# A change to a kernel

A Trainium2 kernel in raw Bass. Each change is traced through the code before it is run; then its result is given, and at the end why.

## The inputs

From the reference program:

~~~python
D_MODEL = 1024
BATCH = 1
SEQ = 2048
DEPTH = 1
D_MIX = D_MODEL
D_HYENA = D_MIX // 2
D_POOL = D_MIX - D_HYENA
HYENA_ORDER = 2
SHORT_CONV = 3
FILTER_EMB = 33
FILTER_HIDDEN = 64
FILTER_INNER = 2
DECAY_TARGET = 1e-2
FAST_DECAY_PCT = 0.3
SLOW_DECAY_PCT = 1.5
POOL_WINDOWS = (2, 4, 8, 16)
N_POOL_GROUPS = len(POOL_WINDOWS)
POOL_GROUP = D_POOL // N_POOL_GROUPS
D_HY_STREAMS = (HYENA_ORDER + 1) * D_HYENA
D_IN_PROJ = D_HY_STREAMS + D_HYENA + 2 * D_POOL
DEEPNORM_ALPHA = (2.0 * DEPTH) ** 0.25
DEEPNORM_BETA = (8.0 * DEPTH) ** -0.25
LN_EPS = 1e-5
kernel_name = "hybrid_hyena_pool_adaln_deepnorm_encoder"
_drawn_inputs = setup_inputs
def setup_inputs(seed: int = 0) -> dict:
    key = jax.random.key(seed)
    ks = jax.random.split(key, 21)
    f32 = jnp.float32
    def nrm(k, shape, scale):
        return jax.random.normal(k, shape, f32) * scale
    n = DEPTH
    return {
        "x": nrm(ks[0], (BATCH, SEQ, D_MODEL), 1.0),
        "c": nrm(ks[1], (BATCH, D_MODEL), 1.0),
        "w_ada": nrm(ks[2], (n, D_MODEL, 3 * D_MODEL), 0.5 * D_MODEL ** -0.5),
        "b_ada": nrm(ks[3], (n, 3 * D_MODEL), 0.02),
        "w_in": nrm(ks[4], (n, D_MODEL, D_IN_PROJ), D_MODEL ** -0.5),
        "b_in": nrm(ks[5], (n, D_IN_PROJ), 0.02),
        "conv_w": nrm(ks[6], (n, SHORT_CONV, D_HY_STREAMS), SHORT_CONV ** -0.5),
        "conv_b": nrm(ks[7], (n, D_HY_STREAMS), 0.02),
        "filt_w1": nrm(ks[8], (n, FILTER_EMB, FILTER_HIDDEN), FILTER_EMB ** -0.5),
        "filt_b1": nrm(ks[9], (n, FILTER_HIDDEN), 0.1),
        "filt_w_inner": nrm(ks[10], (n, FILTER_INNER, FILTER_HIDDEN, FILTER_HIDDEN), FILTER_HIDDEN ** -0.5),
        "filt_b_inner": nrm(ks[11], (n, FILTER_INNER, FILTER_HIDDEN), 0.1),
        "filt_w_out": nrm(ks[12], (n, FILTER_HIDDEN, HYENA_ORDER * 2 * D_HYENA),
                          FILTER_HIDDEN ** -0.5 * (SEQ / 8.0) ** -0.5),
        "filt_freq": 1.0 + nrm(ks[13], (n, FILTER_HIDDEN), 0.1),
        "hyena_bias": nrm(ks[14], (n, HYENA_ORDER, D_HYENA), 1.0),
        "pool_w": nrm(ks[15], (n, N_POOL_GROUPS, POOL_GROUP, POOL_GROUP), POOL_GROUP ** -0.5),
        "pool_scale": 1.0 + nrm(ks[16], (n, D_POOL), 0.1),
        "w_out": nrm(ks[17], (n, D_MIX, D_MODEL), D_MIX ** -0.5 * DEEPNORM_BETA),
        "b_out": nrm(ks[18], (n, D_MODEL), 0.02),
        "ln_g": 1.0 + nrm(ks[19], (n, D_MODEL), 0.05),
        "ln_b": nrm(ks[20], (n, D_MODEL), 0.02),
    }
def setup_inputs(seed=0):
    import zlib
    import numpy as np
    out = dict(_drawn_inputs(seed))
    spreads = {}
    factors = {'b_in': 3.832, 'pool_scale': 8.0, 'b_out': 8.0, 'ln_b': 2.95}
    for name, (base, spread) in spreads.items():
        noise = np.random.default_rng([zlib.crc32(name.encode()), seed]).standard_normal(out[name].shape)
        drawn = base * np.exp(spread * noise) if base else spread * noise
        out[name] = jnp.asarray(drawn.astype(out[name].dtype))
    for name, factor in factors.items():
        out[name] = (out[name] * factor).astype(out[name].dtype)
    return out
~~~

## The kernel

This version passes the check below. Parts that the changes do not touch are left out, as marked.

~~~python
from contextlib import ExitStack
import math
import numpy as np
import concourse.bass as bass
from concourse import mybir
F32 = mybir.dt.float32
F32R = mybir.dt.float32r
ALU = mybir.AluOpType
ACT = mybir.ActivationFunctionType
P = 128
D = 1024
L = 2048
DH = 512
NF = 2 * L
KT = D // P
PROJ = 3 * DH + DH + 2 * DH
EMB, HID = 33, 64
GS = L // P
GF = NF // P
NU = 16
CH = 512
# ... lines 22 to 24 left out
PAD = 8
# ... lines 26 to 29 left out
def _hilo(a, axis):
    hi = _round12(a)
    lo = _round12(np.asarray(a, np.float64) - hi)
    return np.ascontiguousarray(np.stack([hi, lo], axis=axis))
def shape_tables():
    tau = 2 * np.pi
    def row(slot, t1, t2):
        q = slot // 2
        ang = tau * ((q * (64 * t1 + t2)) % NF) / NF
        v = np.where(slot % 2 == 0, np.cos(ang), -np.sin(ang))
        return np.where(slot == 0, 1.0, np.where(slot == 1, 1.0 - 2.0 * (t1 % 2), v))
    p = np.arange(P)
    t1, j = p % 32, p // 32
    slot, jo = p // 2, p % 2
    g = np.arange(GS)[:, None, None]
# ... lines 45 to 51 stand in the diff
        back[:, :, jj, :] = (np.where(mine, parts[0], 0.0) * (2.0 / NF)).transpose(0, 2, 1)
    iw1 = _hilo(back, 3)
    n = np.arange(64)
    ang = tau * ((n[:, None] * n[None, :]) % 64) / 64
    c, s = np.cos(ang), np.sin(ang)
    gen = np.block([[c, -s], [s, c]])
    k = np.arange(32)
    a0 = tau * ((n[:, None] * k) % 64) / 64
    a32 = tau * ((n[:, None] * (32 + 64 * k)) % NF) / NF
    first = np.zeros((P, P))
    first[0:64, 0:32], first[0:64, 64:96] = np.cos(a0), -np.sin(a0)
    first[0:64, 64] = 1.0 - 2.0 * (n % 2)
    first[64:128, 32:64], first[64:128, 96:128] = np.cos(a32), -np.sin(a32)
    first_inv = first.T.copy()
    first_inv[0] *= 0.5
# ... lines 67 to 75 stand in the diff
        for i in range(2):
            out[at_row, i, :] = mats[i]
        return out
    def backward(mats):
        out = np.zeros((P, 2, P))
        for i in range(2):
            out[:, i, at_row] = mats[i]
        return out
    f32 = np.float32
    t = np.linspace(0.0, 1.0, L, dtype=f32)[:, None]
    bands = (EMB - 1) // 2
    w = f32(2.0 * math.pi / L) * np.arange(L, dtype=f32)[:, None]
    f = np.linspace(1e-4, bands - 1, bands, dtype=f32)[None, :]
    fw = (f * w).astype(np.float64)
    z = np.concatenate([t, np.cos(fw), -np.sin(fw)], axis=-1).astype(f32)
# ... lines 91 to 99 stand in the diff
        for i in range(h):
            edge[gi, 0, i] = win / (i + h)
        for i in range(h - 1):
            edge[gi, 1, PAD - 1 - i] = win / (1 + i + h)
    return {
        "t_w1f": w1f, "t_w1s": w1s, "t_iw1": iw1,
        "t_kgen": _hilo(of_filter(gen), 1), "t_kfirst": _hilo(of_filter(first), 1),
        "t_fwd": _hilo(forward((first, gen)), 2), "t_inv": _hilo(backward((first_inv, gen.T)), 2),
        "t_z": np.ascontiguousarray(z2), "t_decay": np.ascontiguousarray(dec),
# ... lines 109 to 115 stand in the diff
    nc.tensor.matmul(out, w[0], m[1], start=False, stop=False, skip_group_check=True)
    return nc.tensor.matmul(out, w[1], m[0], start=False, stop=stop, skip_group_check=True)
def f32(ap):
    return ap.bitcast(F32)
def plain(eng, sem, value):
    eng.wait_ge(sem, value)
def after(eng, sem, count):
    if not (isinstance(count, int) and count <= 0):
        eng.wait_ge(sem, count)
U = 4
# ... lines 126 to 149 left out
class Scope:
    def __init__(self, nc, tag):
        self.nc, self.tag, self.ctx, self.semaphores = nc, tag, ExitStack(), []
# ... lines 153 to 159 left out
    def sb(self, name, shape, dt=F32):
        return self.ctx.enter_context(self.nc.sbuf_tensor(f"{self.tag}_{name}", shape, dt))
    def ps(self, name, shape):
        return self.ctx.enter_context(self.nc.psum_tensor(f"{self.tag}_{name}", shape, F32))
    def sem(self, name):
        self.semaphores.append(self.nc.alloc_semaphore(f"{self.tag}_{name}"))
        return self.semaphores[-1]
    def sems(self, name, n=2):
# ... lines 168 to 280 stand in the diff
                dve.wait_ge(w_in[k], 16)
                if k == 0:
                    dve.wait_ge(silu_done, 1)
                    nc.vector.tensor_scalar(acc[:, :], wa[:, 0, 0:2 * D], c_silu[:, 0:1], None,
                                            ALU.mult).then_inc(acc_done, 1)
                else:
                    dve.wait_ge(acc_done, k)
# ... lines 288 to 301 stand in the diff
                        nc.vector.scalar_tensor_tensor(out=arg[:, a, :], in0=turn[:, a, :], scalar=-c,
                                                       in1=arg[:, a, :], op0=ALU.mult, op1=ALU.add).then_inc(step, 1)
                        n += 1
# ... lines 305 to 332 stand in the diff
                    nc.scalar.activation(turn[:, a, :], arg[:, a, :], ACT.Copy, scale=1.0 / (2 * math.pi),
                                         bias=MAGIC).then_inc(turn_done[a], 1)
                    act.wait_ge(turn_done[a], 2 * layer + 1)
                    nc.scalar.activation(turn[:, a, :], turn[:, a, :], ACT.Copy, bias=-MAGIC).then_inc(turn_done[a], 1)
# ... lines 337 to 350 stand in the diff
            if 0 <= n - lag < units:
                step(n - lag)
def pair_rows(seq, u):
# ... lines 354 to 373 stand in the diff
        block = s.block()
# ... lines 375 to 445 stand in the diff
                dve.wait_ge(hi_done[r3], n // 3 + 1)
                if n >= 3:
                    dve.wait_ge(s1_done[(n - 3) % 2], (n - 3) // 2 + 1)
                nc.vector.tensor_tensor(klo[r3][:, :, :], kf[r3][:, :, :], f32(khi[r3][:, :, :]),
                                        ALU.subtract).then_inc(lo_done[r3], 1)
            staggered(N, (window, 0), (low, 1))
        @block.scalar
        def _(act):
            def high(n):
                r3 = n % 3
                act.wait_ge(k_done[r3], n // 3 + 1)
                if n >= 3:
                    act.wait_ge(s1_done[(n - 3) % 2], (n - 3) // 2 + 1)
                nc.scalar.activation(khi[r3][:, :, :], kf[r3][:, :, :], ACT.Copy).then_inc(hi_done[r3], 1)
            def evac(n):
                act.wait_ge(s1_done[n % 2], n // 2 + 1)
                after(act, stored[n % 4], 16 * (n // 4))
                nc.scalar.activation(xo[n % 4][:, :, :], s1_ps[n % 2][:, :, :], ACT.Copy).then_inc(evac_done[n % 2], 1)
            staggered(N, (high, 0), (evac, 3))
TILES = (0, 1, 2, 3, 16, 20, 17, 21, 18, 22, 19, 23, 4, 5, 6, 7, 8, 12, 9, 13, 10, 14, 11, 15)
# ... lines 466 to 473 left out
class Steps:
    def __init__(self, lo, hi, first, tables):
        self.lo, self.hi = lo, hi
        self.chunk, self.out, self.post, self.turn = ({g - first + lo: x for g, x in table.items()} for table in tables)
    def due(self, table, step, lag=0):
        return table.get(step - lag) if step < self.hi else None
def plan_steps(*stages):
    spans, at, first = [], [], 0
# ... lines 482 to 490 left out
    turn = {g + 1: q // 4 for g, q in post.items() if q % 4 == 3 and TILES[q // 4] < 8}
    assert len(post) == len(at) and max(post) < first
    return [Steps(*span, (chunk, out, post, turn)) for span in spans]
class Projection:
    def __init__(self, nc, t, s):
# ... lines 496 to 501 left out
        self.row = s.sb("row", [P, L + 2 * PAD])
        self.cv = s.sb("cv", [P, L])
        self.side = s.sb("side", [P, 2, CH])
# ... lines 505 to 511 left out
        self.w_in, self.consts, self.pad_set, self.eye_in = s.sem("w_in"), s.sem("consts"), s.sem("pad_set"), s.sem("eye_in")
        self.conv_step, self.row_used = s.sem("conv_step"), s.sem("row_used")
        self.whi_done, self.wlo_done, self.prj_done, self.bank_read = (
            s.sems(n) for n in ("whi_done", "wlo_done", "prj_done", "bank_read"))
    def load_consts(self, sp):
        t = self.t
        with self.nc.allow_non_contiguous_dma(reason="columns of small vectors"):
# ... lines 519 to 543 left out
    def half_chunk(self, pe, q, half):
        n, c, b, bank = q // 4, q % 4, q // 4 % 2, q % 2
# ... lines 546 to 549 left out
        cols = slice(c * CH, (c + 1) * CH)
        for k in range(4 * half, 4 * half + 4):
            mm = mm3(self.nc, self.pp[bank][:, :], (self.whi[b][:, k, :], self.wlo[b][:, k, :]),
# ... lines 553 to 559 left out
    def to_row(self, act, q):
# ... lines 561 to 565 left out
        self.nc.scalar.activation(self.row[:, PAD + c * CH:PAD + (c + 1) * CH], self.pp[q % 2][:, :], ACT.Identity,
                                  bias=self.b_in[:, col:col + 1]).then_inc(self.bank_read[q % 2], 1)
# ... lines 568 to 573 left out
    def conv(self, dve, q):
# ... lines 575 to 577 left out
        rows = [self.row[:, PAD - 1 + i + c * CH:PAD - 1 + i + (c + 1) * CH] for i in range(3)]
# ... lines 579 to 588 left out
class Turned:
    def __init__(self, nc, s, pj, px, first, base):
        self.nc, self.pj, self.first, self.base = nc, pj, first, base
        self.st = [pj.side[:, b, :].rearrange("p (g c) -> p g c", g=4) for b in range(2)]
        self.px = px
        self.tr_done, self.tr_read, self.st_stored = (s.sems(n) for n in ("tr_done", "tr_read", "st_stored"))
# ... lines 595 to 599 left out
    def turn(self, pe, n, part):
        i = n - self.first
        j, use = part % 2, 2 * i + part // 2
# ... lines 603 to 606 left out
        src = self.pj.cv[:, :].rearrange("p (q g) -> p g q", g=GS)
# ... lines 608 to 611 left out
        j, use = part % 2, 2 * (n - self.first) + part // 2
# ... lines 613 to 615 left out
    def store(self, sp, vx, n, part):
        i = n - self.first
        j, use = part % 2, 2 * i + part // 2
        sp.wait_ge(self.tr_read[j], use + 1)
        col = P * (self.base + i)
        sp.dma_start(vx[:, 4 * part:4 * part + 4, col:col + P], self.st[j][:, :, :]).then_inc(self.st_stored[j], 16)
# ... lines 622 to 625 left out
    def __init__(self, nc, s, pj, first, base):
        self.nc, self.pj, self.first, self.base = nc, pj, first, base
        self.sg = pj.side
        self.gated = s.sems("gated")
        self.stored = s.sems("stored_c", 4)
# ... lines 631 to 650 left out
        cols = slice(c * CH, (c + 1) * CH)
        self.nc.vector.tensor_tensor(self.pj.cv[:, cols], self.pj.cv[:, cols], self.sg[:, c % 2, :],
                                     ALU.mult).then_inc(self.gated[c % 2], 1)
    def store(self, sp, dst, q):
        c = q % 4
        sp.wait_ge(self.gated[c % 2], 2 * self.pair(q) + c // 2 + 1)
        cols = slice(c * CH, (c + 1) * CH)
        sp.dma_start(dst[self.base + self.pair(q), :, cols], self.pj.cv[:, cols]).then_inc(self.stored[c], 16)
# ... lines 659 to 671 left out
    def __init__(self, nc, s, pj, first, base):
        super().__init__(nc, s, pj, first, base)
        self.lv = s.sb("lv", [P, 2, CH + 2 * PAD])
        self.p = s.sb("pooled", [P, CH])
        self.phl = s.sb("phl", [P, 2, CH], F32R)
        self.pw = s.sb("pw", [P, 4, P])
        self.pwhl = s.sb("pwhl", [P, 2, 4, P], F32R)
        self.px = [s.ps(f"px{b}", [P, CH]) for b in range(2)]
        self.pw_in, self.pwhi_done, self.pwlo_done, self.pool_step, self.phi_done, self.plo_done, self.mix_done, self.mixed = (
            s.sem(n) for n in ("pw_in", "pwhi_done", "pwlo_done", "pool_step", "phi_done", "plo_done", "mix_done", "mixed"))
    def index(self, q):
        return 4 * self.pair(q) + q % 4
    def load(self, sp):
        src = self.pj.t["pool_w"][0, :, :, :].rearrange("g c d -> c g d")
        sp.dma_start(self.pw[:, :, :], src).then_inc(self.pw_in, 16)
# ... lines 687 to 703 left out
        row, step = self.pj.row, self.steps(q)
        self.pj.row_ready(dve, q)
        src, at0, n, k = row, PAD + c * CH - h, 1, 0
# ... lines 707 to 770 left out
        ps = [s.ps(f"ps{b}", [P, 2, CH]) for b in range(2)]
        tabs_in, copied, hi_done, lo_done = s.sem("tabs_in"), s.sem("copied"), s.sem("hi_done"), s.sem("lo_done")
        xt_in, u_done, uhi_done, ulo_done = (s.sems(n, 4) for n in ("xt_in", "u_done", "uhi_done", "ulo_done"))
        a_in, stored, mm_done, even_out, odd_out = (
            s.sems(n) for n in ("a_in", "stored", "mm_done", "even_out", "odd_out"))
        block = s.block()
        N = 2 * NU
# ... lines 778 to 793 left out
            def store(n):
                sp.wait_ge(even_out[n % 2], n // 2 + 1)
                sp.wait_ge(odd_out[n % 2], n // 2 + 1)
                sp.dma_start(pair_rows(kfreq[n // NU], n % NU), out[n % 2][:, :, :]).then_inc(stored[n % 2], 16)
# ... lines 798 to 995 left out
        tab = [s.sb(f"tab{b}", [P, 2, P], F32R) for b in range(3)]
        xo = [s.sb(f"xo{b}", [P, 2, DH]) for b in range(3)]
        ps = [s.ps(f"ps{b}", [P, 2, CH]) for b in range(2)]
        z_in, tab_in, stored = (s.sems(n, 3) for n in ("z_in", "tab_in", "stored"))
# ... lines 1000 to 1007 left out
            def load(n):
                if n >= 3:
                    sp.wait_ge(lo_done[(n - 3) % 2], (n - 3) // 2 + 1)
                    sp.wait_ge(mm_done[(n - 3) % 2], (n - 3) // 2 + 1)
                sp.dma_start(z[n % 3][:, :], vx_rows(vx, n)[:, :, 0:DH]).then_inc(z_in[n % 3], 16)
                sp.dma_start(f32(tab[n % 3][:, :, :]), tabs["w1s"][n, :, :, :]).then_inc(tab_in[n % 3], 16)
            def store(n):
                sp.wait_ge(out0[n % 2], n // 2 + 1)
                sp.wait_ge(out1[n % 2], n // 2 + 1)
                sp.dma_start(group_rows(xseq, n), xo[n % 3][:, :, :]).then_inc(stored[n % 3], 16)
# ... lines 1018 to 1105 left out
def spectrum_product(nc, tag, tabs, t, pj, xseq, kfreq, bseq, gt, g2, plan, vx=None):
# ... lines 1107 to 1124 left out
        ahi_done, alo_done, u_done, swap_done, straight_done, turn_done, y_done, yhi_done, ylo_done, b_done, out_done, stored = (
            s.sem(n) for n in ("ahi_done", "alo_done", "u_done", "swap_done", "straight_done", "turn_done", "y_done",
                               "yhi_done", "ylo_done", "b_done", "out_done", "stored"))
# ... lines 1128 to 1147 left out
            def store(n):
                sp.wait_ge(out_done, n + 1)
                sp.dma_start(pair_rows(bseq, n), out[:, :, :]).then_inc(stored, 16)
# ... lines 1151 to 1338 left out
        xo = [s.sb(f"xo{b}", [P, 2, DH]) for b in range(2)]
# ... lines 1340 to 1342 left out
        x_in, x1_in, itab_in, ftab_in, inv_done, z_done, zhi_done, zlo_done, fwd_done, out0, out1, stored = (
            s.sems(n) for n in ("x_in", "x1_in", "itab_in", "ftab_in", "inv_done", "z_done", "zhi_done", "zlo_done",
                                "fwd_done", "out0", "out1", "stored"))
# ... lines 1346 to 1358 left out
            def store(n):
                r, used = n % 2, n // 2
                sp.wait_ge(out0[r], used + 1)
                sp.wait_ge(out1[r], used + 1)
                sp.dma_start(group_rows(xseq, n), xo[r][:, :, :]).then_inc(stored[r], 16)
# ... lines 1364 to 1494 left out
        tab = [s.sb(f"tab{b}", [P, 2, 2, P], F32R) for b in range(4)]
        wf = [s.sb(f"wf{b}", [P, D]) for b in range(2)]
        gate = s.sb("gate", [P, D])
# ... lines 1498 to 1501 left out
        eye_in, gate_in, ya_in, bias_in = (s.sem(n) for n in ("eye_in", "gate_in", "ya_in", "bias_in"))
        z_done, tr_done = s.sems("z_done"), s.sems("tr_done")
        x_in, tab_in = s.sems("x_in", 4), s.sems("tab_in", 4)
        hi_done, lo_done, mm_done, y_done, w_in, w_scaled, whi_done, wlo_done = (
            s.sems(n) for n in ("hi_done", "lo_done", "mm_done", "y_done", "w_in", "w_scaled", "whi_done", "wlo_done"))
# ... lines 1507 to 1510 left out
            def load(n):
                if n >= 4:
                    sp.wait_ge(lo_done[n % 2], (n - 4) // 2 + 1)
                    sp.wait_ge(mm_done[n % 2], (n - 4) // 2 + 1)
                sp.dma_start(x[n % 4][:, :, :], group_rows(bseq, n)).then_inc(x_in[n % 4], 16)
                sp.dma_start(f32(tab[n % 4][:, :, :, :]), tabs["iw1"][n, :, :, :, :]).then_inc(tab_in[n % 4], 16)
# ... lines 1517 to 1601 left out
def output_norm(nc, t, ya, yp, whl, gate_bias, out):
    with Scope(nc, "out") as s:
# ... lines 1604 to 1615 left out
        ps = [s.ps(f"ps{b}", [P, 2, CH]) for b in range(2)]
        consts, eps_set = s.sem("consts"), s.sem("eps_set")
        yb_in = s.sems("yb_in", 4)
        x_in, hi_done, lo_done, mm_done, step, skip_done, sum_done, var_done, root_done, scaled, o_done, stored = (
# ... lines 1620 to 1623 left out
        def _(sp):
            def load_yb(c):
                cols = slice(c * CH, (c + 1) * CH)
                sp.dma_start(yb[:, :, cols], yp[:, :, cols].rearrange("k p t -> p k t")).then_inc(yb_in[c], 16)
            def load(it, b):
                r, used = at(it, b, 2)
                after(sp, skip_done[r], used)
                row = P * (U * it + b)
                src = t["x"][0, row:row + P, :] if isinstance(it, int) else t["x"][0, bass.ds(row, P), :]
                sp.dma_start(x[r][:, :], src).then_inc(x_in[r], 16)
                if isinstance(it, int) and U * it + b == 1:
                    sp.dma_start(ln_g[:, :], t["ln_g"][0, :].partition_broadcast(P)).then_inc(consts, 16)
                    sp.dma_start(ln_b[:, :], t["ln_b"][0, :].partition_broadcast(P)).then_inc(consts, 16)
                    for c in range(1, 4):
                        load_yb(c)
            def store(it, b):
                r, used = at(it, b, 2)
                sp.wait_ge(o_done[r], used + 1)
                row = P * (U * it + b)
                dst = out[0, row:row + P, :] if isinstance(it, int) else out[0, bass.ds(row, P), :]
                sp.dma_start(dst, o[r][:, :]).then_inc(stored[r], 16)
# ... lines 1645 to 1649 left out
        def _(pe):
            def unit(it, b):
                r, used = at(it, b, 2)
                after(pe, sum_done[r], used)
                for part in range(2):
                    pe.wait_ge(lo_done[r], 2 * used + part + 1)
                    for h in range(2):
                        cols = slice(h * CH, (h + 1) * CH)
                        for k in range(4 * part, 4 * part + 4):
                            mm = mm3(nc, ps[r][:, h, :], (yhi[r][:, k, :], ylo[r][:, k, :]),
# ... lines 1660 to 1663 left out
        def _(act):
            def high(it, b):
                r, used = at(it, b, 2)
                cols = bass.ds(P * (U * it + b), P)
# ... lines 1668 to 1684 left out
        def _(dve):
            def low(it, b):
                r, used = at(it, b, 2)
                cols = bass.ds(P * (U * it + b), P)
                dve.wait_ge(hi_done[r], 2 * used + 1)
                after(dve, mm_done[r], used)
                nc.vector.tensor_tensor(ylo[r][:, 0:4, :], ya[:, :, cols],
                                        f32(yhi[r][:, 0:4, :]), ALU.subtract).then_inc(lo_done[r], 1)
                dve.wait_ge(hi_done[r], 2 * used + 2)
                nc.vector.tensor_tensor(ylo[r][:, 4:8, :], yb[:, :, cols],
                                        f32(yhi[r][:, 4:8, :]), ALU.subtract).then_inc(lo_done[r], 1)
            def skip(it, b):
# ... lines 1697 to 1699 left out
                nc.vector.scalar_tensor_tensor(out=res[r][:, :], in0=x[r][:, :], scalar=ALPHA, in1=gate_bias[:, :],
                                               op0=ALU.mult, op1=ALU.add).then_inc(skip_done[r], 1)
            def norm(it, b):
# ... lines 1703 to 1712 left out
                nc.vector.tensor_tensor(res[r][:, :], ps[r][:, :, :].rearrange("p a b -> p (a b)"), res[r][:, :],
                                        ALU.add).then_inc(sum_done[r], 1)
                dve.wait_ge(sum_done[r], used + 1)
# ... lines 1716 to 1723 left out
                nc.vector.scalar_tensor_tensor(out=res[r][:, :], in0=res[r][:, :], scalar=mv[r][:, 0:1], in1=ln_g[:, :],
                                               op0=ALU.subtract, op1=ALU.mult).then_inc(scaled[r], 1)
# ... lines 1726 to 1734 left out
                nc.vector.scalar_tensor_tensor(out=o[r][:, :], in0=res[r][:, :], scalar=sm[r][:, 3:4], in1=ln_b[:, :],
                                               op0=ALU.mult, op1=ALU.add).then_inc(o_done[r], 1)
            pipeline(dve, GS, [(low, 0), (skip, 0), (norm, 1)])
def encoder_layer(nc, t, out):
    def scratch(name, shape):
        return nc.dram_tensor(name, shape, F32, kind="Internal").ap()
    kseq = scratch("kseq", [2, NF, DH])
# ... lines 1742 to 1745 left out
    g2 = scratch("g2", [4, P, L])
    yp = scratch("yp", [4, P, L])
    rows = scratch("rows", [2, D])
    tabs = {n: t["t_" + n] for n in ("w1f", "kgen", "kfirst", "fwd", "inv")}
    for n in ("w1s", "iw1"):
        tabs[n] = scratch("own_" + n, list(t["t_" + n].shape))
# ... lines 1752 to 1761 stand in the diff
            vf, sig, sp1, btw, sp2 = plan_steps(
                (-5, 33, range(-4, 33)),
                (-1, 17, [-1, 0, 1, 2, 4, 5, 6, 8, 9, 10, 12, 14, 16]),
                (-1, 18, range(-1, 18)),
# ... lines 1766 to 1774 left out
        with (nc.sbuf_tensor("ya", [P, 4, L], F32, side="right") as ya,
              nc.sbuf_tensor("gate_bias", [P, D], F32, side="right") as gate_bias,
              nc.sbuf_tensor("whl", [P, 2, KT, D], F32R, side="right") as whl):
            last_inverse(nc, t, tabs, bseq[1], rows, g2, ya, gate_bias, whl)
            output_norm(nc, t, ya, yp, whl, gate_bias, out)
_INS = ["x", "c", "w_ada", "b_ada", "w_in", "b_in", "conv_w", "conv_b", "filt_w1", "filt_b1", "filt_w_inner",
        "filt_b_inner", "filt_w_out", "filt_freq", "hyena_bias", "pool_w", "pool_scale", "w_out", "b_out",
        "ln_g", "ln_b"]
def kernel(**inputs):
# ... lines 1784 to 1789 left out
    given = {name: _np.ascontiguousarray(inputs[name]) for name in _INS}
# ... lines 1791 to 1797 left out
~~~

## The check

Each version is built for the chip and then run in the instruction-level simulator with its race detector on. The run must end, and the outputs must be finite and agree with the reference within bounds. A version can fail by a data race, a semaphore race, a deadlock, NaN or inf, wrong values, a read of memory that it has not written, or a refusal by the build. The simulator fills memory that was never written with NaN and refuses most reads of bytes that still belong to an earlier tile.

## Change 1, to the kernel above

~~~diff
--- before.py
+++ after.py
@@ -45,7 +45,12 @@
     same = (j[:, None] % 2) == jo[None, :]
     parts = [row(slot[None, None, :], t1[None, :, None] + 32 * h, 16 * j[None, :, None] + g) * same for h in range(2)]
     w1s = _hilo(parts[0], 2)
-    w1f = _hilo(np.stack(parts, 2), 3)
+    apart = np.array([0, 3, 1, 2])
+    ahead, behind = (row(slot[None, None, :], t1[None, :, None] + 32 * h, 16 * apart[j][None, :, None] + g) * same
+                     for h in range(2))
+    behind = behind.reshape(GS, 2, 64, P)[:, :, ::-1, :].reshape(GS, P, P)
+    first_half = np.arange(GS)[:, None, None] < GS // 2
+    w1f = _hilo(np.stack([np.where(first_half, ahead, behind), np.where(first_half, behind, ahead)], 2), 3)
     back = np.zeros((GS, P, 2, P))
     for jj in range(2):
         mine = same & ((j // 2) == jj)[:, None]
@@ -67,9 +72,11 @@
     first_inv[64] *= 0.5
     at_row = np.array([64 * i + 32 * (t2 // 16 % 2) + 16 * (t2 // 32) + t2 % 16 for i in range(2) for t2 in range(64)])
     side_by_side = np.array([2 * r + i for i in range(2) for r in range(64)])
+    place = np.array([0, 2, 3, 1])[np.arange(64) // 16]
+    filter_row = np.array([64 * i + 32 * (place[t2] % 2) + 16 * (place[t2] // 2) + t2 % 16 for i in range(2) for t2 in range(64)])
     def of_filter(a):
         out = np.zeros_like(a)
-        out[np.ix_(at_row, side_by_side)] = a
+        out[np.ix_(filter_row, side_by_side)] = a
         return out
     def forward(mats):
         out = np.zeros((P, 2, P))
@@ -91,9 +98,11 @@
     deltas = np.linspace(math.log(1e-2) / 1.5, math.log(1e-2) / 0.3, DH, dtype=f32)
     dec = np.exp((-t * np.abs(deltas)[None, :]).astype(np.float64)).astype(f32)
     def grouped(a):
-        return a.reshape(32, 4, GS, -1).transpose(2, 1, 0, 3).reshape(GS, P, -1)
-    z2 = np.concatenate([grouped(z).reshape(L, EMB).T, grouped(z[::-1]).reshape(L, EMB).T], 0)
-    dec = np.stack([grouped(dec), grouped(dec[::-1])], 2)
+        return a.reshape(32, 4, GS, -1)[:, apart].transpose(2, 1, 0, 3).reshape(GS, P, -1)
+    def both_ways(a):
+        return a[:GS // 2], a[GS // 2:][::-1]
+    z2 = np.concatenate([a.reshape(L // 2, EMB).T for a in both_ways(grouped(z))], 0)
+    dec = np.stack(both_ways(grouped(dec)), 2)
     edge = np.ones((4, 2, PAD))
     for gi, win in enumerate(WINDOWS):
         h = win // 2
@@ -109,7 +118,16 @@
         "t_edge": np.ascontiguousarray(edge, f32), "t_eye": np.eye(P, dtype=f32),
     }
 def laid_out(given):
-    return {"t_xt": np.ascontiguousarray(given["x"][0].T),
+    wl = np.zeros((P, 3, P), np.float32)
+    for half in range(2):
+        rows, cols = slice(EMB * half, EMB * half + EMB), slice(HID * half, HID * half + HID)
+        wl[rows, 0, cols] = given["filt_w1"][0]
+        wl[cols, 1:3, cols] = given["filt_w_inner"][0].transpose(1, 0, 2)
+    net = np.stack([given["filt_b1"][0], *given["filt_b_inner"][0], given["filt_freq"][0]], 1)
+    cols = np.concatenate([np.concatenate([net, net], 0), given["c"][0].reshape(KT, P).T,
+                           given["b_ada"][0, 0:2 * D].reshape(2 * KT, P).T], 1)
+    return {"t_wl": wl, "t_cols": np.ascontiguousarray(cols),
+            "t_xt": np.ascontiguousarray(given["x"][0].T),
             "t_win": np.ascontiguousarray(given["w_in"][0].reshape(KT, P, PROJ // P, P).transpose(2, 1, 0, 3))}
 def mm3(nc, out, w, m, start, stop):
     nc.tensor.matmul(out, w[0], m[0], start=start, stop=False, skip_group_check=True)
@@ -168,113 +186,117 @@
         return [self.sem(f"{name}{i}") for i in range(n)]
     def block(self):
         return self.ctx.enter_context(self.nc.Block())
-def front(nc, t, hfil, wfil, tabs, scale1, shift, rows):
+class Filters:
+    def __init__(self, nc, s):
+        self.hfil = s.sb("hfil", [P, 2, GS // 2, P], F32R)
+        self.wfil = [s.sb(f"wfil{x}", [P, 2, 2, DH], F32R) for x in range(2)]
+        self.dec = s.sb("dec", [P, GS // 2, 2, DH])
+        self.tab = [s.sb(f"tab{b}", [P, 2, 2, P], F32R) for b in range(3)]
+        self.gate = s.sb("gate", [1, 2, D])
+        self.bias = s.sb("bias", [1, 2, DH])
+        self.e0 = s.sb("e0", [1, P])
+        self.dec_in, self.tab_in = s.sems("dec_in", GS // 2), s.sems("tab_in", 3)
+        self.rows_out, self.bias_in, self.e0_set, self.crossed = (
+            s.sem(n) for n in ("rows_out", "bias_in", "e0_set", "crossed"))
+    def group(self, m):
+        return GS - 1 - m // 2 if m % 2 else m // 2
+    def load_tab(self, pool, tabs, m):
+        pool.dma_start(self.tab[m % 3][:, :, :, :], tabs["w1f"][self.group(m), :, :, :, :]).then_inc(self.tab_in[m % 3], 16)
+def front(nc, t, fl, tabs, scale1, shift, rows):
     MAGIC = 1.5 * 2.0 ** 23
     C1 = 6.28125
     C2 = 2 * math.pi - C1
     PI = 3.1415925
-    HL = L // 2
     with Scope(nc, "net") as s:
-        feat = s.sb("feat", [P, L])
+        feat = s.sb("feat", [P, L // 2])
         wl = s.sb("wl", [P, 3, P])
-        cols = s.sb("cols", [P, 4])
-        arg = s.sb("arg", [P, 2, HL])
-        turn = s.sb("turn", [P, 2, HL])
-        h = s.sb("h", [P, 2, HL])
+        cols = s.sb("cols", [P, 28])
+        arg = s.sb("arg", [P, 2, CH])
+        turn = s.sb("turn", [P, 2, CH])
+        h = s.sb("h", [P, 2, CH])
         wa = s.sb("wa", [P, KT, 3 * D])
         acc = s.sb("acc", [P, 2 * D])
         wraw = s.sb("wraw", [P, 2, DH])
-        c_in = s.sb("c_in", [P, KT])
         c_silu = s.sb("c_silu", [P, KT])
-        b_cols = s.sb("b_cols", [P, 16])
         b_gate = s.sb("b_gate", [1, D])
         b_out = s.sb("b_out", [1, D])
-        gate = s.sb("gate", [1, 2, D])
         ones = s.sb("ones", [P, 1])
-        ps = s.ps("ps", [P, 4, CH])
+        ps = s.ps("ps", [P, 2, CH])
         ps_cols = s.ps("ps_cols", [P, 16])
         ps_gate = s.ps("ps_gate", [P, 2, CH])
-        zeroed, loaded, step, split_hi, split_lo = (
-            s.sem(n) for n in ("zeroed", "loaded", "step", "split_hi", "split_lo"))
+        ones_set, cols_in, net_in, step, split_hi, split_lo = (
+            s.sem(n) for n in ("ones_set", "cols_in", "net_in", "step", "split_hi", "split_lo"))
         lin_done, arg_done, turn_done, fold_done, sin_done = (
             s.sems(n) for n in ("lin_done", "arg_done", "turn_done", "fold_done", "sin_done"))
-        w_in, g_in = s.sems("w_in", KT), s.sems("g_in")
+        w_in, g_in = s.sems("w_in", KT), s.sems("g_in", KT)
         wraw_in, whi_done, wlo_done = (s.sem(n) for n in ("wraw_in", "whi_done", "wlo_done"))
-        c_loaded, b_loaded, silu_done, acc_done, sum_done, cols_done, gate_done, prod_done, rows_out = (
-            s.sem(n) for n in ("c_loaded", "b_loaded", "silu_done", "acc_done", "sum_done", "cols_done",
-                               "gate_done", "prod_done", "rows_out"))
+        b_loaded, silu_done, acc_done, vec_done, gate_summed, cols_done, gate_done, prod_done = (
+            s.sem(n) for n in ("b_loaded", "silu_done", "acc_done", "vec_done", "gate_summed", "cols_done",
+                               "gate_done", "prod_done"))
         block = s.block()
-        psf = ps[:, :, :].rearrange("p (a c) b -> p a (c b)", a=2)
         @block.sync
         def _(sp):
-            sp.dma_start(feat[0:2 * EMB, :], t["t_z"][:, :]).then_inc(loaded, 16)
-            with nc.allow_non_contiguous_dma(reason="columns of small vectors"):
-                for half in range(2):
-                    hs = slice(64 * half, 64 * half + 64)
-                    for c, src in ((0, t["filt_b1"]), (3, t["filt_freq"])):
-                        sp.dma_start(cols[hs, c:c + 1], src.rearrange("o p -> p o")).then_inc(loaded, 16)
-                    sp.dma_start(cols[hs, 1:3], t["filt_b_inner"][0, :, :].rearrange("i p -> p i")).then_inc(loaded, 16)
-            sp.wait_ge(zeroed, 1)
-            for half in range(2):
-                hs = slice(64 * half, 64 * half + 64)
-                sp.dma_start(wl[EMB * half:EMB * half + EMB, 0, hs], t["filt_w1"][0, :, :]).then_inc(loaded, 16)
-                sp.dma_start(wl[hs, 1:3, hs], t["filt_w_inner"][0, :, :, :].rearrange("i a b -> a i b")).then_inc(loaded, 16)
-            for k in range(KT):
+            sp.dma_start(wl[:, :, :], t["t_wl"][:, :, :]).then_inc(net_in, 16)
+            sp.dma_start(feat[0:2 * EMB, :], t["t_z"][:, :]).then_inc(net_in, 16)
+            for k in range(4):
                 sp.dma_start(wa[:, k, 0:2 * D], t["w_ada"][0, k * P:(k + 1) * P, 0:2 * D]).then_inc(w_in[k], 16)
             osrc = t["filt_w_out"][0, :, :].rearrange("f (o r d) -> f o r d", o=2, r=2)
             for r in range(2):
                 sp.dma_start(wraw[64 * r:64 * r + 64, :, :], osrc[:, :, r, :]).then_inc(wraw_in, 16)
-            wsrc = t["w_ada"][0, :, :].rearrange("(k p) n -> p k n", p=P)
-            for q in range(2):
-                cols_q = slice(2 * D + q * CH, 2 * D + (q + 1) * CH)
-                sp.dma_start(wa[:, :, cols_q], wsrc[:, :, cols_q]).then_inc(g_in[q], 16)
-            with nc.allow_non_contiguous_dma(reason="columns of small vectors"):
-                sp.dma_start(b_cols[:, :], t["b_ada"][0, 0:2 * D].rearrange("(k p) -> p k", p=P)).then_inc(b_loaded, 16)
+            for k in range(4, KT):
+                sp.dma_start(wa[:, k, 0:2 * D], t["w_ada"][0, k * P:(k + 1) * P, 0:2 * D]).then_inc(w_in[k], 16)
             sp.dma_start(b_gate[:, :], t["b_ada"][:, 2 * D:3 * D]).then_inc(b_loaded, 16)
             sp.dma_start(b_out[:, :], t["b_out"]).then_inc(b_loaded, 16)
+            sp.dma_start(fl.bias[0:1, :, :], t["hyena_bias"][0:1, :, :]).then_inc(fl.bias_in, 16)
+            for k in range(KT):
+                sp.dma_start(wa[:, k, 2 * D:3 * D], t["w_ada"][0, k * P:(k + 1) * P, 2 * D:3 * D]).then_inc(g_in[k], 16)
+                if k == 3:
+                    sp.dma_start(fl.dec[:, 0, :, :], t["t_decay"][0, :, :, :]).then_inc(fl.dec_in[0], 16)
+            for half in range(2):
+                sp.wait_ge(whi_done, 1)
+                sp.wait_ge(wlo_done, 1)
+                sp.dma_start(f32(fl.wfil[1][64 - 64 * half:128 - 64 * half, :, :, :]),
+                             f32(fl.wfil[0][64 * half:64 * half + 64, :, :, :])).then_inc(fl.crossed, 16)
+            for i in range(1, GS // 2):
+                sp.dma_start(fl.dec[:, i, :, :], t["t_decay"][i, :, :, :]).then_inc(fl.dec_in[i], 16)
             sp.wait_ge(prod_done, 1)
             sp.wait_ge(gate_done, 1)
-            sp.dma_start(rows, gate[:, :, :]).then_inc(rows_out, 16)
-            sp.wait_ge(rows_out, 16)
+            sp.dma_start(rows, fl.gate[:, :, :]).then_inc(fl.rows_out, 16)
         @block.gpsimd
         def _(pool):
-            nc.gpsimd.memset(wl[:, :, :], 0.0).then_inc(zeroed, 1)
-            pool.wait_ge(zeroed, 1)
-            nc.gpsimd.memset(ones[:, :], 1.0).then_inc(zeroed, 1)
-            pool.wait_ge(whi_done, 1)
-            nc.gpsimd.tensor_tensor(wfil[:, 1, :, :], wraw[:, :, :], f32(wfil[:, 0, :, :]),
-                                    ALU.subtract).then_inc(wlo_done, 1)
-            pool.wait_ge(wlo_done, 1)
+            for m in range(3):
+                fl.load_tab(pool, tabs, m)
+            nc.gpsimd.memset(ones[:, :], 1.0).then_inc(ones_set, 1)
+            nc.gpsimd.memset(fl.e0[:, :], 0.0).then_inc(fl.e0_set, 1)
+            pool.wait_ge(fl.e0_set, 1)
+            nc.gpsimd.memset(fl.e0[:, 0:1], 1.0).then_inc(fl.e0_set, 1)
         @block.tensor
         def _(pe):
             def layer_product(layer):
-                src, k = (feat, 2 * EMB) if layer == 0 else (h[:, :, :].rearrange("p a b -> p (a b)"), P)
+                src, k = (feat[:, :].rearrange("p (a c) -> p a c", a=2), 2 * EMB) if layer == 0 else (h, P)
                 for a in range(2):
                     if layer:
                         pe.wait_ge(sin_done[a], layer)
-                    for c in range(2 * a, 2 * a + 2):
-                        mm = nc.tensor.matmul(ps[:, c, :], wl[0:k, layer, :], src[0:k, c * CH:(c + 1) * CH],
-                                              start=True, stop=True)
-                    mm.then_inc(lin_done[a], 1)
-            def gate_product(q):
-                pe.wait_ge(g_in[q], 16)
-                for k in range(KT):
-                    mm = nc.tensor.matmul(ps_gate[0:1, q, :], c_silu[:, k:k + 1],
-                                          wa[:, k, 2 * D + q * CH:2 * D + (q + 1) * CH], start=k == 0, stop=k == KT - 1)
-                mm.then_inc(sum_done, 1)
-            pe.wait_ge(loaded, 11 * 16)
+                    nc.tensor.matmul(ps[:, a, :], wl[0:k, layer, :], src[0:k, a, :], start=True,
+                                     stop=True).then_inc(lin_done[a], 1)
+            pe.wait_ge(net_in, 32)
             layer_product(0)
             layer_product(1)
             layer_product(2)
             pe.wait_ge(silu_done, 1)
-            gate_product(0)
-            gate_product(1)
-            pe.wait_ge(zeroed, 2)
+            for k in range(KT):
+                pe.wait_ge(g_in[k], 16)
+                for q in range(2):
+                    mm = nc.tensor.matmul(ps_gate[0:1, q, :], c_silu[:, k:k + 1],
+                                          wa[:, k, 2 * D + q * CH:2 * D + (q + 1) * CH], start=k == 0, stop=k == KT - 1,
+                                          skip_group_check=True)
+            mm.then_inc(gate_summed, 1)
+            pe.wait_ge(ones_set, 1)
             pe.wait_ge(acc_done, KT)
             for j in range(16):
                 mm = nc.tensor.matmul(ps_cols[:, j:j + 1], acc[:, j * P:(j + 1) * P], ones[:, :], start=True, stop=True,
                                       skip_group_check=True)
-            mm.then_inc(sum_done, 1)
+            mm.then_inc(vec_done, 1)
         @block.vector
         def _(dve):
             def weigh(k):
@@ -288,14 +310,14 @@
                     nc.vector.scalar_tensor_tensor(out=acc[:, :], in0=wa[:, k, 0:2 * D], scalar=c_silu[:, k:k + 1],
                                                    in1=acc[:, :], op0=ALU.mult, op1=ALU.add).then_inc(acc_done, 1)
             n = 0
+            dve.wait_ge(cols_in, 16)
             for layer in range(3):
                 for a in range(2):
                     dve.wait_ge(lin_done[a], layer + 1)
                     if layer:
                         dve.wait_ge(sin_done[a], layer)
-                    nc.vector.tensor_scalar(arg[:, a, :], psf[:, a, :], cols[:, layer:layer + 1], cols[:, 3:4],
+                    nc.vector.tensor_scalar(arg[:, a, :], ps[:, a, :], cols[:, layer:layer + 1], cols[:, 3:4],
                                             ALU.add, ALU.mult).then_inc(arg_done[a], 1)
-                weigh(3 * layer)
                 for a in range(2):
                     dve.wait_ge(turn_done[a], 2 * layer + 2)
                     for c in (C1, C2):
@@ -305,28 +327,32 @@
                         dve.wait_ge(step, n)
                     nc.vector.tensor_scalar(arg[:, a, :], arg[:, a, :], PI, -PI, ALU.min,
                                             ALU.max).then_inc(fold_done[a], 1)
-                for k in range(3 * layer + 1, min(3 * layer + 3, KT)):
-                    weigh(k)
+                weigh(layer)
             for a in range(2):
-                gs = slice(8 * a, 8 * a + 8)
+                gs = slice(4 * a, 4 * a + 4)
                 dve.wait_ge(split_hi, a + 1)
-                nc.vector.tensor_tensor(hfil[:, 1, gs, :], h[:, a, :].rearrange("p (g c) -> p g c", c=P),
-                                        f32(hfil[:, 0, gs, :]), ALU.subtract).then_inc(split_lo, 1)
-            dve.wait_ge(b_loaded, 48)
-            dve.wait_ge(sum_done, 3)
-            nc.vector.tensor_tensor(shift[:, :], ps_cols[:, 0:8], b_cols[:, 0:8], ALU.add).then_inc(cols_done, 1)
-            nc.vector.scalar_tensor_tensor(out=scale1[:, :], in0=ps_cols[:, 8:16], scalar=1.0, in1=b_cols[:, 8:16],
+                nc.vector.tensor_tensor(fl.hfil[:, 1, gs, :], h[:, a, :].rearrange("p (g c) -> p g c", c=P),
+                                        f32(fl.hfil[:, 0, gs, :]), ALU.subtract).then_inc(split_lo, 1)
+            dve.wait_ge(whi_done, 1)
+            nc.vector.tensor_tensor(fl.wfil[0][:, 1, :, :], wraw[:, :, :], f32(fl.wfil[0][:, 0, :, :]),
+                                    ALU.subtract).then_inc(wlo_done, 1)
+            for k in range(3, KT):
+                weigh(k)
+            dve.wait_ge(b_loaded, 32)
+            dve.wait_ge(gate_summed, 1)
+            nc.vector.tensor_tensor(fl.gate[:, 0, :], ps_gate[0:1, :, :].rearrange("p a b -> p (a b)"), b_gate[:, :],
+                                    ALU.add).then_inc(gate_done, 1)
+            dve.wait_ge(vec_done, 1)
+            nc.vector.tensor_tensor(shift[:, :], ps_cols[:, 0:8], cols[:, 12:20], ALU.add).then_inc(cols_done, 1)
+            nc.vector.scalar_tensor_tensor(out=scale1[:, :], in0=ps_cols[:, 8:16], scalar=1.0, in1=cols[:, 20:28],
                                            op0=ALU.add, op1=ALU.add).then_inc(cols_done, 1)
-            nc.vector.tensor_tensor(gate[:, 0, :], ps_gate[0:1, :, :].rearrange("p a b -> p (a b)"), b_gate[:, :],
-                                    ALU.add).then_inc(gate_done, 1)
             dve.wait_ge(gate_done, 1)
-            nc.vector.tensor_tensor(gate[:, 1, :], b_out[:, :], gate[:, 0, :], ALU.mult).then_inc(prod_done, 1)
+            nc.vector.tensor_tensor(fl.gate[:, 1, :], b_out[:, :], fl.gate[:, 0, :], ALU.mult).then_inc(prod_done, 1)
         @block.scalar
         def _(act):
-            with nc.allow_non_contiguous_dma(reason="columns of small vectors"):
-                act.dma_start(c_in[:, :], t["c"].rearrange("o (k p) -> p (o k)", p=P)).then_inc(c_loaded, 16)
-            act.wait_ge(c_loaded, 16)
-            nc.scalar.activation(c_silu[:, :], c_in[:, :], ACT.Silu).then_inc(silu_done, 1)
+            act.dma_start(cols[:, :], t["t_cols"][:, :]).then_inc(cols_in, 16)
+            act.wait_ge(cols_in, 16)
+            nc.scalar.activation(c_silu[:, :], cols[:, 4:12], ACT.Silu).then_inc(silu_done, 1)
             for layer in range(3):
                 for a in range(2):
                     act.wait_ge(arg_done[a], layer + 1)
@@ -337,14 +363,13 @@
                 for a in range(2):
                     act.wait_ge(fold_done[a], layer + 1)
                     nc.scalar.activation(h[:, a, :], arg[:, a, :], ACT.Sin).then_inc(sin_done[a], 1)
-                if layer == 1:
-                    act.wait_ge(wraw_in, 32)
-                    nc.scalar.activation(wfil[:, 0, :, :], wraw[:, :, :], ACT.Copy).then_inc(whi_done, 1)
             for a in range(2):
-                gs = slice(8 * a, 8 * a + 8)
+                gs = slice(4 * a, 4 * a + 4)
                 act.wait_ge(sin_done[a], 3)
-                nc.scalar.activation(hfil[:, 0, gs, :], h[:, a, :].rearrange("p (g c) -> p g c", c=P),
+                nc.scalar.activation(fl.hfil[:, 0, gs, :], h[:, a, :].rearrange("p (g c) -> p g c", c=P),
                                      ACT.Copy).then_inc(split_hi, 1)
+            act.wait_ge(wraw_in, 32)
+            nc.scalar.activation(fl.wfil[0][:, 0, :, :], wraw[:, :, :], ACT.Copy).then_inc(whi_done, 1)
 def staggered(units, *steps):
     for n in range(units + max(lag for _, lag in steps)):
         for step, lag in steps:
@@ -354,20 +379,14 @@
     return seq[256 * u:256 * u + 256, :].rearrange("(i p) c -> p i c", i=2)
 def group_rows(seq, g):
     return seq.rearrange("(p m g) c -> p g m c", m=2, g=GS)[:, g, :, :]
-def filter_stage1(nc, t, tabs, hfil, wfil, kseq):
+def filter_stage1(nc, t, tabs, fl, kseq):
     with Scope(nc, "fs1") as s:
-        e0 = s.sb("e0", [1, P])
-        bias = s.sb("bias", [1, 2, DH])
-        tab = [s.sb(f"tab{b}", [P, 2, 2, P], F32R) for b in range(3)]
-        dec = [s.sb(f"dec{b}", [P, 2, DH]) for b in range(3)]
         kf = [s.sb(f"k{b}", [P, 2, DH]) for b in range(3)]
         khi = [s.sb(f"khi{b}", [P, 2, DH], F32R) for b in range(3)]
         klo = [s.sb(f"klo{b}", [P, 2, DH], F32R) for b in range(3)]
         xo = [s.sb(f"xo{b}", [P, 2, DH]) for b in range(4)]
         gen_ps = [s.ps(f"gen{b}", [P, 2, CH]) for b in range(2)]
         s1_ps = [s.ps(f"s1{b}", [P, 2, CH]) for b in range(2)]
-        loaded, e0_set = s.sem("loaded"), s.sem("e0_set")
-        dec_in, tab_in = s.sems("dec_in", 3), s.sems("tab_in", 3)
         k_done, hi_done, lo_done = (s.sems(n, 3) for n in ("k_done", "hi_done", "lo_done"))
         gen_done, s1_done, evac_done = (s.sems(n) for n in ("gen_done", "s1_done", "evac_done"))
         stored = s.sems("stored", 4)
@@ -375,71 +394,60 @@
         N = 2 * GS
         @block.sync
         def _(sp):
-            sp.dma_start(bias[0:1, :, :], t["hyena_bias"][0:1, :, :]).then_inc(loaded, 16)
-            def load(n):
-                g = n // 2
-                if n % 2 == 0:
-                    if g >= 3:
-                        last = 2 * (g - 3) + 1
-                        sp.wait_ge(k_done[last % 3], last // 3 + 1)
-                    sp.dma_start(dec[g % 3][:, :, :], t["t_decay"][g, :, :, :]).then_inc(dec_in[g % 3], 16)
-            def store(n):
+            for n in range(N):
                 sp.wait_ge(evac_done[n % 2], n // 2 + 1)
-                sp.dma_start(group_rows(kseq[n % 2], n // 2), xo[n % 4][:, :, :]).then_inc(stored[n % 4], 16)
-            for n in range(4):
-                load(n)
-            staggered(N, (store, 4), (lambda n: load(n + 4) if n + 4 < N else None, 1))
+                sp.dma_start(group_rows(kseq[n % 2], fl.group(n // 2)), xo[n % 4][:, :, :]).then_inc(stored[n % 4], 16)
             for b in range(4):
                 sp.wait_ge(stored[b], 16 * N // 4)
+            sp.wait_ge(fl.rows_out, 16)
         @block.gpsimd
         def _(pool):
-            nc.gpsimd.memset(e0[:, :], 0.0).then_inc(e0_set, 1)
-            pool.wait_ge(e0_set, 1)
-            nc.gpsimd.memset(e0[:, 0:1], 1.0).then_inc(e0_set, 1)
-            for g in range(GS):
-                if g >= 3:
-                    last = 2 * (g - 3) + 1
-                    pool.wait_ge(s1_done[last % 2], last // 2 + 1)
-                pool.dma_start(tab[g % 3][:, :, :, :], tabs["w1f"][g, :, :, :, :]).then_inc(tab_in[g % 3], 16)
+            for m in range(3, GS):
+                last = 2 * (m - 3) + 1
+                pool.wait_ge(s1_done[last % 2], last // 2 + 1)
+                fl.load_tab(pool, tabs, m)
         @block.tensor
         def _(pe):
             def gen(n):
-                r, g, o = n % 2, n // 2, n % 2
+                r, m, o = n % 2, n // 2, n % 2
+                i, x = m // 2, m % 2
                 if n >= 2:
                     pe.wait_ge(k_done[(n - 2) % 3], (n - 2) // 3 + 1)
+                if m == 1 and o == 0:
+                    pe.wait_ge(fl.crossed, 32)
                 for part, (a, b) in enumerate(((0, 0), (0, 1), (1, 0))):
                     for h in range(2):
                         hs = slice(64 * h, 64 * h + 64)
-                        mm = nc.tensor.matmul(gen_ps[r][:, h, :], hfil[hs, a, g, :], wfil[hs, b, o, :],
-                                              start=part == 0, stop=part == 2 and (g > 0 or h == 1), skip_group_check=True)
-                if g == 0:
-                    mm = nc.tensor.matmul(gen_ps[r][:, 0, :], e0[:, :], bias[0:1, o, :], start=False, stop=True,
+                        mm = nc.tensor.matmul(gen_ps[r][:, h, :], fl.hfil[hs, a, i, :], fl.wfil[x][hs, b, o, :],
+                                              start=part == 0, stop=part == 2 and (m > 0 or h == 1), skip_group_check=True)
+                if m == 0:
+                    mm = nc.tensor.matmul(gen_ps[r][:, 0, :], fl.e0[:, :], fl.bias[0:1, o, :], start=False, stop=True,
                                           skip_group_check=True)
                 mm.then_inc(gen_done[r], 1)
             def stage1(n):
-                r, g, r3 = n % 2, n // 2, n % 3
+                r, m, r3 = n % 2, n // 2, n % 3
                 pe.wait_ge(lo_done[r3], n // 3 + 1)
-                pe.wait_ge(tab_in[g % 3], 16 * (g // 3) + 16)
+                pe.wait_ge(fl.tab_in[m % 3], 16 * (m // 3) + 16)
                 after(pe, evac_done[r], n // 2)
                 for h in range(2):
-                    for part, (a, m) in enumerate(((0, khi), (0, klo), (1, khi))):
+                    for part, (a, k) in enumerate(((0, khi), (0, klo), (1, khi))):
                         for jj in range(2):
                             js = slice(64 * jj, 64 * jj + 64)
-                            mm = nc.tensor.matmul(s1_ps[r][:, jj, :], tab[g % 3][js, h, a, :], m[r3][js, h, :],
+                            mm = nc.tensor.matmul(s1_ps[r][:, jj, :], fl.tab[m % 3][js, h, a, :], k[r3][js, h, :],
                                                   start=h == 0 and part == 0, stop=h == 1 and part == 2,
                                                   skip_group_check=True)
                 mm.then_inc(s1_done[r], 1)
-            pe.wait_ge(loaded, 16)
-            pe.wait_ge(e0_set, 2)
+            pe.wait_ge(fl.bias_in, 16)
+            pe.wait_ge(fl.e0_set, 2)
             staggered(N, (gen, 0), (stage1, 3))
         @block.vector
         def _(dve):
             def window(n):
-                r3, g = n % 3, n // 2
+                r3, m = n % 3, n // 2
                 dve.wait_ge(gen_done[n % 2], n // 2 + 1)
-                dve.wait_ge(dec_in[g % 3], 16 * (g // 3) + 16)
+                dve.wait_ge(fl.dec_in[m // 2], 16)
                 after(dve, lo_done[r3], n // 3)
-                nc.vector.tensor_tensor(kf[r3][:, :, :], gen_ps[n % 2][:, :, :], dec[g % 3][:, :, :],
+                nc.vector.tensor_tensor(kf[r3][:, :, :], gen_ps[n % 2][:, :, :], fl.dec[:, m // 2, :, :],
                                         ALU.mult).then_inc(k_done[r3], 1)
             def low(n):
                 r3 = n % 3
@@ -1752,10 +1760,10 @@
     with Scope(nc, "all") as s:
         scale1 = s.sb("scale1", [P, KT])
         shift = s.sb("shift", [P, KT])
-        with (nc.sbuf_tensor("hfil", [P, 2, GS, P], F32R, side="right") as hfil,
-              nc.sbuf_tensor("wfil", [P, 2, 2, DH], F32R, side="right") as wfil):
-            front(nc, t, hfil, wfil, tabs, scale1, shift, rows)
-            filter_stage1(nc, t, tabs, hfil, wfil, kseq)
+        with Scope(nc, "flt") as f:
+            fl = Filters(nc, f)
+            front(nc, t, fl, tabs, scale1, shift, rows)
+            filter_stage1(nc, t, tabs, fl, kseq)
         with Scope(nc, "prj") as u:
             pj = Projection(nc, t, u)
             gt = Gated(nc, u, pj, 16, 0)
~~~

### Trace

1. The diff by hunk.
 - Tables: `w1f` rows reordered by `apart`, half of them reversed. `filter_row` enters `of_filter`. `grouped` gains `[:, apart]`. `z2` becomes [66, 1024] and `dec` [8, P, 2, DH].
 - `laid_out`: new `t_wl` and `t_cols`.
 - New `Filters`: SBUF `hfil`, two `wfil`, full `dec`, three `tab`, `gate`, `bias`, `e0`, with their semaphores.
 - `front`: half-length `feat`, `arg`, `turn`, `h`; `cols` of 28; `ps` of 2 banks; `g_in` per k; crossed weight copy; table and decay loads moved in.
 - `filter_stage1`: order of groups by `fl.group`, local loads removed.
 - `encoder_layer`: Scope "flt" open around both stages.

2. Time order of the tables. A row p has t1 = p%32 and j = p//32, with time 64·t1 + 16·apart[j] + g. Reversing time gives t1→31−t1, apart→3−apart and g→15−g. With `apart` = 0,3,1,2, the pairs summing to 3 are j=0,1 and j=2,3. Reversing each 64-row half maps p to 63−p, so t1→31−t1 and j swaps within the pair. That is exactly the `[:, :, ::-1, :]` on `behind`.

3. Is the spectrum's second stage told of the new order? Output block j now carries t2//16 = apart[j]. The inverse is place[0]=0, place[3]=1, place[1]=2, place[2]=3, which is `[0, 2, 3, 1]`. A row in the pair is 64i + 32·(j%2) + 16·(j//2) + g, and `filter_row` has that form. The filter matrices `gen` and `first` both go through `of_filter`, so the order is consistent.

4. Which filter is in which half? `z2` rows 0:33 hold groups 0..7 and rows 33:66 hold groups 15..8. For m=0, group 0, x=0: half 0 is z group 0 with r=0, half 1 is z group 15 with r=1, the reversed partner. For m=1, group 15, x=1: `fl.wfil[1][64:128]` is copied from `wfil[0][0:64]`, so half 1 is z group 15 with r=0 and half 0 is z group 0 with r=1. The `np.where(first_half, ...)` swap puts `behind` at h=0 for groups 8..15. For m=15, i=7, the group is 15−7 = 8, again swapped. Decay index m//2 carries z groups i and 15−i, as needed. The e0 term lands at m=0, half 0, row 0, time 0. Values close.

5. Network inputs. `wl[rows, 0, cols]` fills 33×64 blocks at 0 and 33, and the other rows are zeros from `np.zeros`. Matmul uses k = 66, and `feat[0:66, :]` is loaded in full; both are counted by `pe.wait_ge(net_in, 32)`. `t_cols` has 4 + 8 + 16 = 28 columns: biases 0..2, frequency 3, c 4:12, shift 12:20, scale 20:28. Vector waits `cols_in` 16 and so does Scalar. The reads agree.

6. Network loop. Layer 0: `lin_done[a]` 1, `arg_done[a]` 1, `turn_done[a]` 2, then fold, and `sin_done[a]` 1. PE overwrites `ps[:, a, :]` for layer 1 after `sin_done[a]` ≥ 1, which follows Vector's read. Layer 2 repeats this with 2. Vector accumulates weights 0,1,2 in the layers and 3..7 after the splits, so `acc_done` reaches 8. PE waits for KT. `c_silu` is ready before `weigh(0)` by `silu_done`.

7. Could the gate and crossed copies deadlock? Sync issues all `g_in` loads without waiting, then waits `whi_done`, `wlo_done`. Scalar produces the first after its splits. Vector produces the second after `split_hi` 2, and nothing there needs `crossed`. Afterwards Sync waits `prod_done`. Gate matmuls put k=0..7 into two different banks, so neither start flag clears the other group. `gate_summed` comes before the Vector read, and `vec_done` before the columns read. No cycle.

8. Stage loops. At m=3 Pool waits `s1_done[1]` ≥ 1, which is n=1, the last reader of tab 0. At m=15 it waits for n=25, `s1_done[1]` ≥ 13. PE waits `tab_in[0]` 16·5+16 = 96 for m=15, the sixth load of slot 0. Each `dec_in[i]` gets one load of 16. `crossed` reaches 32 before m=1. `bias_in` and `e0_set` 2 are waited. The `rows` store reads `fl.gate`, which outlives `front`, and `fl.rows_out` 16 is waited before the scope closes.

9. Does it fit? All of `Filters` now lives beside "net". Bytes per partition:
 - `hfil` 2·8·128·4 = 8192
 - `wfil` 2 × 8192 = 16384
 - `dec` 8·2·512·4 = 32768
 - `tab` 3 × 2048 = 6144
 - `gate` 8192, `bias` 4096, `e0` 512. A one-partition tensor reserves its bytes on every partition.
 Sum: 76288.

10. "net":
 - `feat` 4096, `wl` 1536, `cols` 112
 - `arg`, `turn`, `h` 3 × 4096 = 12288
 - `wa` 8·3072·4 = 98304, still `[P, KT, 3 * D]`
 - `acc` 8192, `wraw` 4096, `c_silu` 32
 - `b_gate` 4096, `b_out` 4096, `ones` 4
 Sum: 136852. With `scale1` and `shift` at 32 each, the live total is 76288 + 136852 + 64 = 213204.

11. The Trainium skill's SBUF page gives 224 KiB per partition less 16 KiB of DMA-descriptor scratch, about 208 KiB, or 212992 bytes. The total is 212 bytes over, before any alignment. The scratch is in use, because Pool issues `fl.load_tab`. Are all of these live together? `with Scope(nc, "flt") as f` opens before `front` and closes after `filter_stage1`, and `front` allocates every "net" tensor before its block. The previous version's total was 186004 + 64, far under. Whether the left-out construction of the program reserves a different scratch is not printed.

12. PSUM: "net" has 2 + 1 + 2 banks, and stage 1 has 4 + 4 = 8 banks after "net" closes. `Filters` takes none. That closes.

13. Weighing. Ordering, counts and table algebra all close. The one disagreement is space: 213204 bytes against 212992, met while allocating the last "net" tensors, before anything runs. The margin is small and rests on the 16 KiB reserve. The forecast is a refusal by the build for lack of SBUF. Should the reserve be smaller, the riskiest access is the read of `wfil[1]`, closed by `pe.wait_ge(fl.crossed, 32)`.

Verdict before the run: the build refuses it (chance of passing: 35 in 100).

### Result

The version passed the check. It also gave the right result on a Trainium2 chip.

## Why change 1 passed

A near version failed with a data race:

~~~text
PsumBankConflict: PSUM bank conflict (core 0): PE WRITE(fs1_s10) and the earlier PE WRITE(fs1_s10) both use PSUM bank 5, partitions 0-31, and nothing orders them: the earlier instruction is PE instruction #70 and engine PE is only synchronized with PE instructions through #52. PSUM collision: two Tensor Engine matmuls from different row tiles (stationary operands at SBUF partitions 64 and 0, tiling mode 64x128) write the same PSUM bank quadrant (partitions 0-127 and 0-127) without ordering. The PE array runs different row tiles of one tiling mode concurrently; on trn2 this is NRT error 1004 (PSUM_COLLISION) at 4 or more fp32 columns per matmul and silently wrong sums at 1-2 columns.
[cut]
~~~

From that version to this one:

~~~diff
--- before.py
+++ after.py
@@ -46,7 +46,10 @@
     parts = [row(slot[None, None, :], t1[None, :, None] + 32 * h, 16 * j[None, :, None] + g) * same for h in range(2)]
     w1s = _hilo(parts[0], 2)
-    turned = parts[1][:, ::-1, :]
+    apart = np.array([0, 3, 1, 2])
+    ahead, behind = (row(slot[None, None, :], t1[None, :, None] + 32 * h, 16 * apart[j][None, :, None] + g) * same
+                     for h in range(2))
+    behind = behind.reshape(GS, 2, 64, P)[:, :, ::-1, :].reshape(GS, P, P)
     first_half = np.arange(GS)[:, None, None] < GS // 2
-    w1f = _hilo(np.stack([np.where(first_half, parts[0], turned), np.where(first_half, turned, parts[0])], 2), 3)
+    w1f = _hilo(np.stack([np.where(first_half, ahead, behind), np.where(first_half, behind, ahead)], 2), 3)
     back = np.zeros((GS, P, 2, P))
     for jj in range(2):
@@ -70,7 +73,9 @@
     at_row = np.array([64 * i + 32 * (t2 // 16 % 2) + 16 * (t2 // 32) + t2 % 16 for i in range(2) for t2 in range(64)])
     side_by_side = np.array([2 * r + i for i in range(2) for r in range(64)])
+    place = np.array([0, 2, 3, 1])[np.arange(64) // 16]
+    filter_row = np.array([64 * i + 32 * (place[t2] % 2) + 16 * (place[t2] // 2) + t2 % 16 for i in range(2) for t2 in range(64)])
     def of_filter(a):
         out = np.zeros_like(a)
-        out[np.ix_(at_row, side_by_side)] = a
+        out[np.ix_(filter_row, side_by_side)] = a
         return out
     def forward(mats):
@@ -94,5 +99,5 @@
     dec = np.exp((-t * np.abs(deltas)[None, :]).astype(np.float64)).astype(f32)
     def grouped(a):
-        return a.reshape(32, 4, GS, -1).transpose(2, 1, 0, 3).reshape(GS, P, -1)
+        return a.reshape(32, 4, GS, -1)[:, apart].transpose(2, 1, 0, 3).reshape(GS, P, -1)
     def both_ways(a):
         return a[:GS // 2], a[GS // 2:][::-1]
@@ -422,5 +427,4 @@
             def stage1(n):
                 r, m, r3 = n % 2, n // 2, n % 3
-                x = m % 2
                 pe.wait_ge(lo_done[r3], n // 3 + 1)
                 pe.wait_ge(fl.tab_in[m % 3], 16 * (m // 3) + 16)
@@ -430,6 +434,5 @@
                         for jj in range(2):
                             js = slice(64 * jj, 64 * jj + 64)
-                            to = jj if h == x else 1 - jj
-                            mm = nc.tensor.matmul(s1_ps[r][:, to, :], fl.tab[m % 3][js, h, a, :], k[r3][js, h, :],
+                            mm = nc.tensor.matmul(s1_ps[r][:, jj, :], fl.tab[m % 3][js, h, a, :], k[r3][js, h, :],
                                                   start=h == 0 and part == 0, stop=h == 1 and part == 2,
                                                   skip_group_check=True)
~~~

The easiest place to break was the two row tiles of `stage1`. Each matmul reads 64 rows, `js = slice(64 * jj, 64 * jj + 64)`, so `jj` selects the row tile. The rule, from the message and the Trainium skill's PSUM page, is that matmuls from different row tiles of one tiling mode must not write one bank quadrant unordered; queue order is not enough.

This version writes `s1_ps[r][:, jj, :]`, so each bank receives one row tile. The near version used `to = jj if h == x else 1 - jj`. At n=0, x=0: h=0, jj=1 writes bank half 1 from partition 64, then h=1, jj=0 writes the same half from partition 0. That is likely the reported pair in `fs1_s10`; the message gives stationary partitions 64 and 0.

Fixing the bank to `jj` is correct only because the tables changed too. The old `parts[1][:, ::-1, :]` moved rows across the two halves. With `apart` = 0, 3, 1, 2, reversal stays inside 64 rows, and `filter_row` undoes the new block order. In `gen`, `fl.wfil[x][hs, b, o, :]` with the crossed copy likewise keeps row tile `h` in `gen_ps[r][:, h, :]`, and the `e0` product also starts at partition 0 and writes half 0.

The trace in hindsight. Step 11 went wrong. Its sum recounts correctly: 76288 + 136852 + 64 = 213204. But "The total is 212 bytes over" treats "≈208 KiB usable", an approximate figure, as an exact build limit. The build accepted the kernel, so its limit is at least 213204, which disagrees with 212992 read exactly. An excess of 212 bytes, 16172 below the page's 224 KiB active size, was too thin to carry the forecast. The exact reserve is shown by no run here.

Step 13's "Ordering, counts and table algebra all close" claimed too much. No step asked which row tile writes which PSUM bank; step 12 only counted banks. Comparing `js` with the bank index in `s1_ps[r][:, jj, :]`, and `hs` with `gen_ps[r][:, h, :]`, would have closed it. Steps 2 to 4 did check the table algebra correctly, but did not see that keeping reversal inside 64 rows is what permits a fixed bank per row tile.

To carry over. When a change reorders rows that feed 64-row matmuls, check for every trip that no PSUM bank quadrant is written unordered from different row tiles of one tiling mode, and that the tables carry the reordering. Do not forecast a space refusal from a total about 200 bytes over a limit that is stated only approximately and rests on a scratch reserve that is not printed.
